# Move the first weight pair's operand sums and one token difference from the vector engine to the Pool engine, and normalise the last two token tiles one at a time

A Trainium2 kernel in raw Bass, reviewed for correctness before it was run.

## The reference

~~~python
import math
import jax
import jax.numpy as jnp
from jax import lax
import numpy as np
D_MODEL = 2048
BATCH = 1
SEQ = 512
DEPTH = 1
HEAD_DIM = D_MODEL // 16
N_HEADS_MOBA = 6
N_HEADS_FOX = 6
N_HEADS_MEM = 4
W_MOBA = N_HEADS_MOBA * HEAD_DIM
W_FOX = N_HEADS_FOX * HEAD_DIM
W_MEM = N_HEADS_MEM * HEAD_DIM
MIX_WIDTH = W_MOBA + W_FOX + W_MEM
IN_WIDTH = 4 * W_MOBA + 4 * W_FOX + N_HEADS_FOX + 2 * W_MEM
N_MEM = 256
MOBA_BLOCK = 256
MOBA_TOPK = 3
MOBA_Q_CHUNK = 16
FOX_Q_BLOCK = 128
T5_BUCKETS = 32
T5_MAX_DIST = 128
EPS = 1e-6
NEG = -1e30
kernel_name = "hybrid_moba_fox_memory_parallel_heads"
def rms_norm(x, g):
    xf = x.astype(jnp.float32)
    y = xf * lax.rsqrt(jnp.mean(xf * xf, axis=-1, keepdims=True) + EPS)
    return (y * g.astype(jnp.float32)).astype(x.dtype)
def split_heads(t, n_heads):
    b, s, _ = t.shape
    return t.reshape(b, s, n_heads, HEAD_DIM).transpose(0, 2, 1, 3)
def merge_heads(t):
    b, h, s, d = t.shape
    return t.transpose(0, 2, 1, 3).reshape(b, s, h * d)
def t5_bucket(dist):
    n = jnp.maximum(dist, 0)
    max_exact = T5_BUCKETS // 2
    nf = jnp.maximum(n, 1).astype(jnp.float32)
    large = max_exact + (jnp.log(nf / max_exact) / math.log(T5_MAX_DIST / max_exact)
                         * (T5_BUCKETS - max_exact)).astype(jnp.int32)
    large = jnp.minimum(large, T5_BUCKETS - 1)
    return jnp.where(n < max_exact, n, large)
def in_splits():
    sizes = [W_MOBA] * 4 + [W_FOX] * 4 + [N_HEADS_FOX] + [W_MEM] * 2
    return [int(v) for v in np.cumsum(sizes)[:-1]]
def moba_attention(q, k, v, rel_bias):
    b, h, s, dh = q.shape
    nb = -(-s // MOBA_BLOCK)
    pad = nb * MOBA_BLOCK - s
    k_blk = jnp.pad(k, ((0, 0), (0, 0), (0, pad), (0, 0))).reshape(b, h, nb, MOBA_BLOCK, dh)
    v_blk = jnp.pad(v, ((0, 0), (0, 0), (0, pad), (0, 0))).reshape(b, h, nb, MOBA_BLOCK, dh)
    k_mean = jnp.mean(k_blk.astype(jnp.float32), axis=3)
    scale = dh ** -0.5
    kk = max(min(MOBA_TOPK, nb - 1), 1)
    q_blk_id = jnp.arange(s) // MOBA_BLOCK
    gate = jnp.einsum('bhsd,bhnd->bhsn', q, k_mean.astype(q.dtype),
                      preferred_element_type=jnp.float32)
    past = jnp.arange(nb)[None, :] < q_blk_id[:, None]
    gate = jnp.where(past, gate, NEG)
    _, sel = lax.top_k(gate, kk)
    sel_valid = sel < q_blk_id[:, None]
    n_chunks = s // MOBA_Q_CHUNK
    q_c = q.reshape(b, h, n_chunks, MOBA_Q_CHUNK, dh).transpose(2, 0, 1, 3, 4)
    sel_c = sel.reshape(b, h, n_chunks, MOBA_Q_CHUNK, kk).transpose(2, 0, 1, 3, 4)
    val_c = sel_valid.reshape(b, h, n_chunks, MOBA_Q_CHUNK, kk).transpose(2, 0, 1, 3, 4)
    starts = jnp.arange(n_chunks, dtype=jnp.int32) * MOBA_Q_CHUNK
    b_idx = jnp.arange(b)[:, None, None, None]
    h_idx = jnp.arange(h)[None, :, None, None]
    h_idx5 = h_idx[..., None]
    blk_off = jnp.arange(MOBA_BLOCK)
    def chunk_fn(args):
        qc, selc, validc, start = args
        tq = start + jnp.arange(MOBA_Q_CHUNK)
        own = start // MOBA_BLOCK
        k_own = lax.dynamic_index_in_dim(k_blk, own, axis=2, keepdims=False)
        v_own = lax.dynamic_index_in_dim(v_blk, own, axis=2, keepdims=False)
        dist_own = tq[:, None] - (own * MOBA_BLOCK + blk_off)[None, :]
        l_own = jnp.einsum('bhqd,bhkd->bhqk', qc, k_own,
                           preferred_element_type=jnp.float32) * scale
        l_own = l_own + rel_bias[:, t5_bucket(dist_own)]
        l_own = jnp.where(dist_own >= 0, l_own, NEG)
        k_sel = k_blk[b_idx, h_idx, selc]
        v_sel = v_blk[b_idx, h_idx, selc]
        l_sel = jnp.einsum('bhqd,bhqnkd->bhqnk', qc, k_sel,
                           preferred_element_type=jnp.float32) * scale
        dist_sel = tq[None, None, :, None, None] - (selc[..., None] * MOBA_BLOCK + blk_off)
        l_sel = l_sel + rel_bias[h_idx5, t5_bucket(dist_sel)]
        l_sel = jnp.where(validc[..., None], l_sel, NEG)
        l_sel = l_sel.reshape(b, h, MOBA_Q_CHUNK, kk * MOBA_BLOCK)
        p = jax.nn.softmax(jnp.concatenate([l_sel, l_own], axis=-1), axis=-1).astype(v.dtype)
        out = jnp.einsum('bhqm,bhqmd->bhqd', p[..., :kk * MOBA_BLOCK],
                         v_sel.reshape(b, h, MOBA_Q_CHUNK, kk * MOBA_BLOCK, dh))
        out = out + jnp.einsum('bhqk,bhkd->bhqd', p[..., kk * MOBA_BLOCK:], v_own)
        return out.astype(q.dtype)
    out = lax.map(chunk_fn, (q_c, sel_c, val_c, starts))
    return out.transpose(1, 2, 0, 3, 4).reshape(b, h, s, dh)
def forgetting_attention(q, k, v, log_f):
    b, h, s, dh = q.shape
    c = jnp.cumsum(log_f, axis=-1)
    n_blk = s // FOX_Q_BLOCK
    q_c = q.reshape(b, h, n_blk, FOX_Q_BLOCK, dh).transpose(2, 0, 1, 3, 4)
    c_c = c.reshape(b, h, n_blk, FOX_Q_BLOCK).transpose(2, 0, 1, 3)
    starts = jnp.arange(n_blk, dtype=jnp.int32) * FOX_Q_BLOCK
    kpos = jnp.arange(s)
    scale = dh ** -0.5
    def blk_fn(args):
        qb, cb, start = args
        tq = start + jnp.arange(FOX_Q_BLOCK)
        l = jnp.einsum('bhqd,bhkd->bhqk', qb, k, preferred_element_type=jnp.float32) * scale
        l = l + cb[..., None] - c[:, :, None, :]
        l = jnp.where(kpos[None, :] <= tq[:, None], l, NEG)
        p = jax.nn.softmax(l, axis=-1).astype(v.dtype)
        return jnp.einsum('bhqk,bhkd->bhqd', p, v)
    out = lax.map(blk_fn, (q_c, c_c, starts))
    return out.transpose(1, 2, 0, 3, 4).reshape(b, h, s, dh)
def memory_attention(q, k, v):
    l = jnp.einsum('bhqd,bhmd->bhqm', q, k, preferred_element_type=jnp.float32) * (HEAD_DIM ** -0.5)
    p = jax.nn.softmax(l, axis=-1).astype(v.dtype)
    return jnp.einsum('bhqm,bhmd->bhqd', p, v)
def setup_inputs(seed: int = 0) -> dict:
    key = jax.random.key(seed)
    ks = jax.random.split(key, 11)
    f32 = jnp.float32
    x = jax.random.normal(ks[0], (BATCH, SEQ, D_MODEL), f32)
    mem = jax.random.normal(ks[1], (BATCH, N_MEM, D_MODEL), f32)
    w_in = jax.random.normal(ks[2], (DEPTH, D_MODEL, IN_WIDTH), f32) * D_MODEL ** -0.5
    b_forget = 2.0 + 0.5 * jax.random.normal(ks[3], (DEPTH, N_HEADS_FOX), f32)
    w_mem_kv = jax.random.normal(ks[4], (DEPTH, D_MODEL, 2 * W_MEM), f32) * D_MODEL ** -0.5
    w_out = jax.random.normal(ks[5], (DEPTH, MIX_WIDTH, D_MODEL), f32) * MIX_WIDTH ** -0.5
    g_pre = 1.0 + 0.1 * jax.random.normal(ks[6], (DEPTH, D_MODEL), f32)
    g_post = 1.0 + 0.1 * jax.random.normal(ks[7], (DEPTH, D_MODEL), f32)
    g_mem = 1.0 + 0.1 * jax.random.normal(ks[8], (DEPTH, D_MODEL), f32)
    rel_bias = 0.5 * jax.random.normal(ks[9], (N_HEADS_MOBA, T5_BUCKETS), f32)
    return {"x": x, "mem": mem, "w_in": w_in, "b_forget": b_forget, "w_mem_kv": w_mem_kv,
            "w_out": w_out, "g_pre": g_pre, "g_post": g_post, "g_mem": g_mem,
            "rel_bias": rel_bias}
def reference(x, mem, w_in, b_forget, w_mem_kv, w_out, g_pre, g_post, g_mem, rel_bias):
    for layer in range(DEPTH):
        h = rms_norm(x, g_pre[layer])
        proj = jnp.einsum('bsd,de->bse', h, w_in[layer])
        qa, ka, va, ga, qb, kb, vb, gb, fb, qm, gm = jnp.split(proj, in_splits(), axis=-1)
        out_a = moba_attention(split_heads(qa, N_HEADS_MOBA), split_heads(ka, N_HEADS_MOBA),
                               split_heads(va, N_HEADS_MOBA), rel_bias)
        log_f = jax.nn.log_sigmoid((fb + b_forget[layer]).astype(jnp.float32)).transpose(0, 2, 1)
        out_b = forgetting_attention(split_heads(qb, N_HEADS_FOX), split_heads(kb, N_HEADS_FOX),
                                     split_heads(vb, N_HEADS_FOX), log_f)
        mkv = jnp.einsum('bmd,de->bme', rms_norm(mem, g_mem[layer]), w_mem_kv[layer])
        km, vm = jnp.split(mkv, 2, axis=-1)
        out_m = memory_attention(split_heads(qm, N_HEADS_MEM), split_heads(km, N_HEADS_MEM),
                                 split_heads(vm, N_HEADS_MEM))
        y = jnp.concatenate([merge_heads(out_a) * jax.nn.silu(ga),
                             merge_heads(out_b) * jax.nn.silu(gb),
                             merge_heads(out_m) * jax.nn.silu(gm)], axis=-1)
        o = jnp.einsum('bse,ed->bsd', y, w_out[layer])
        x = x + rms_norm(o, g_post[layer])
    return x
_drawn_inputs = setup_inputs
def setup_inputs(seed=0):
    import zlib
    import numpy as np
    out = dict(_drawn_inputs(seed))
    spreads = {}
    factors = {'g_mem': 2.897}
    for name, (base, spread) in spreads.items():
        noise = np.random.default_rng([zlib.crc32(name.encode()), seed]).standard_normal(out[name].shape)
        drawn = base * np.exp(spread * noise) if base else spread * noise
        out[name] = jnp.asarray(drawn.astype(out[name].dtype))
    for name, factor in factors.items():
        out[name] = (out[name] * factor).astype(out[name].dtype)
    return out
~~~

## The kernel before

This version passed the check below.

Parts that the change does not touch are left out, as marked.

~~~python
import math
from contextlib import ExitStack
import numpy as np
import concourse.bass as bass
from concourse import mybir
F32 = mybir.dt.float32
F32R = mybir.dt.float32r
BF16 = mybir.dt.bfloat16
ALU = mybir.AluOpType
ACTF = mybir.ActivationFunctionType
AX_X = mybir.AxisListType.X
P = 128
D = 2048
S = 512
T2 = S // 2
KT = D // P
KH = KT // 2
QB = S // P
NMEM = 256
MB = NMEM // P
DH = 128
NA, NB, NM = 6, 6, 4
NAB = NA + NB
NH = NAB + NM
WG = NA * DH
SCALE = DH ** -0.5
EPS = 1e-6
NEG = -1e30
BIG = 3e38
BUCKETS, MAX_DIST = 32, 128
TABLE = 640
COL_F = 8 * WG
COL_QM = COL_F + NB
COL_GM = COL_QM + NM * DH
PW = KH * P
RAW = 6
RING = 3
OUT_RING = 5
SUMS = 3
STRIPS_MEM = 2 * NM
MEM_PIECES = 2 * STRIPS_MEM
PAIRS = NM + 2 * NAB
PRODUCTS = 7
OPERANDS = MEM_PIECES + PRODUCTS * PAIRS
PIECES = MEM_PIECES + 4 * PAIRS
OCH = D // 512
OUT_GROUPS = OCH // 2
SUBS = KH // 2
TILES = MB + QB
LAST_TILE = NAB - 1 - KH
TOK_A, TOK_B, TOK_C, TOK_D, TOK_E, TOK_F, TOK_G = range(7)
R11, R21, R22, R12 = range(4)
WHOLE = {TOK_A: 0, TOK_D: 1, TOK_F: 2}
LATE = {TOK_B: 0, TOK_C: 1, TOK_E: 2, TOK_G: 3}
Y_PART = {TOK_A: (0, 0), TOK_B: (0, 0), TOK_D: (1, 0), TOK_E: (0, 1), TOK_F: (1, 1), TOK_G: (1, 0)}
Y_ORDER = [TOK_A, TOK_D, TOK_B, TOK_C, TOK_E, TOK_G, TOK_F]
LATE_ORDER = [TOK_B, TOK_C, TOK_E, TOK_G]
PIECE_OF = {TOK_A: R11, TOK_D: R12, TOK_G: R22}
SUM_OF = {TOK_B: 0, TOK_C: 1, TOK_E: 2, TOK_F: 3}
SUM_USER = [TOK_B, TOK_C, TOK_E, TOK_F]
DRAM_SUM = {TOK_B: ((1, 0), (1, 1)), TOK_C: (None, (0, 0)), TOK_E: ((0, 0), (1, 0)), TOK_F: (None, (0, 1))}
CHAINED = {TOK_C: TOK_B, TOK_F: TOK_C}
SUM_QUARTERS = [(g, i, j) for i in (TOK_B, TOK_E, TOK_C, TOK_F) for g in (0, 1) for j in range(4)]
LOAD_AFTER = {5: 2, 6: 3, 7: 4, 9: 5}
TURN_AFTER = {3: (1, 0), 4: (1, 1), 5: (2, 0)}
TURNS = 4 * (TILES - MB)
ROOTS = 4
WARM_UP = 12
KEEP_WARM = 4
BETWEEN_HALVES = 10
SERIES = [1.0 / (2 * k + 1) for k in range(8, 0, -1)]
LOW_AT = [P * i * (i + 1) // 2 for i in range(QB - 1)]
MASK_PARTS = QB + QB - 2
def quarters_of(p):
    return [n for n in range(len(SUM_QUARTERS)) if 2 + 3 * n // 4 == p]
def operand(p, i):
    return MEM_PIECES + PRODUCTS * p + i
def piece(p, j):
    return MEM_PIECES + 4 * p + j
OUT_PRODUCTS = [(0, TOK_A), (0, TOK_D), (1, TOK_A)] + [
    (g, i) for g in range(OUT_GROUPS) for i in (TOK_B, TOK_C, TOK_E, TOK_F) + ((TOK_D,) if g else ()) + (TOK_G,)]
STEPS = [(g, i, j) for g, i in OUT_PRODUCTS for j in ((0, 2, 3, 1) if (g, i) == (0, TOK_D) else range(SUBS))]
STEP_OF = {step: n for n, step in enumerate(STEPS)}
OUT_PART = {TOK_A: (0, 0), TOK_D: (0, 1), TOK_G: (1, 1)}
LAST_STEPS = len(STEPS) - SUBS
X_AFTER = (LAST_STEPS - 5, LAST_STEPS - 1)
FINISH_DURING = {LAST_STEPS - SUBS + 1: (0, 2), LAST_STEPS - SUBS + 2: (1, 3)}
def out_operand(step):
# ... lines 89 to 95 left out
def bucket_rows():
# ... lines 97 to 100 left out
    b = np.where(dist < exact, np.maximum(dist, 0), np.minimum(large, BUCKETS - 1))
    hot = (b[None, :] == np.arange(BUCKETS)[:, None]) & (dist >= 0)[None, :]
    return np.concatenate([hot, NEG * (dist < 0)[None, :]]).astype(np.float32)
class MHead:
# ... lines 105 to 128 left out
def build(nc, x, mem, w_in, b_forget, w_mem_kv, w_out, g_pre, g_post, g_mem, rel_bias, buckets, out):
    ctx = ExitStack()
    with ctx:
        base = [(nc.sbuf_base + 31) // 32 * 32]
        def place(name, shape, dt, at=None):
            off = base[0] if at is None else at
            t = nc.alloc_sbuf_tensor_at(name, shape, dt, offset=off)
# ... lines 136 to 196 left out
        def token_operand(i):
            both = both_parts(i)
            return both[:, :, 0], both[:, :, 1]
        def token_f32(i):
            return parts_f32[:, LATE[i], :, 1] if i in LATE else whole_f32[:, WHOLE[i], :, 1]
        def mem_tile(part, kt):
# ... lines 203 to 212 left out
        def pb(name):
            return ctx.enter_context(nc.psum_tensor(name, [P, S], F32))
# ... lines 215 to 227 left out
        table_dram = nc.dram_tensor("table_dram", [NA, TABLE], F32).ap()
        toep_dram = nc.dram_tensor("toep_dram", [NA * P, S], F32).ap()
        negc_dram = nc.dram_tensor("negc_dram", [NB, S], F32).ap()
        y_dram = nc.dram_tensor("y_dram", [NH * P, S], F32).ap()
        sum_dram = {(g, i): nc.dram_tensor(f"sum_dram{g}{i}", [KH * P, S], F32).ap()
                    for g in range(OUT_GROUPS) for i in SUM_OF}
        y_dram_v = y_dram.rearrange("(e p) s -> p e s", p=P)
        def sem(name):
            return ctx.enter_context(nc.semaphore(name))
# ... lines 237 to 345 left out
        def turn_ps(pair, b):
            return mem_ps[b] if pair == 0 else tile_ps[b % 4]
        def raw_tile(m):
            return raw[:, m % RAW]
        def sum_tile(p, s):
            return sums[:, (4 * p + s) % SUMS]
        def first_taken(engine, p, half):
# ... lines 353 to 390 left out
        def _(sp):
            def load_tile(t):
                if t == 4:
                    sp.wait_ge(bank_turned, 8)
                    sp.wait_ge(squares_done, 1)
                if t == 5:
                    sp.wait_ge(mem_squared, 1)
                sp.dma_start(stage[:, t % 4], token_tile(t)).then_inc(stage_landed[t - MB], 16)
            def load_memory(half):
                cols = slice(D // 2 * half, D // 2 * (half + 1))
                for i in range(MB):
                    sp.dma_start(stage[:, i, cols], token_tile(i)[:, cols]).then_inc(mem_landed[i][half], 16)
            def load(m, src):
                before = m - RAW
                if before >= PIECES:
                    sp.wait_ge(lo_done, out_operand(STEPS[before - PIECES]) + 1)
                elif before >= MEM_PIECES:
# ... lines 408 to 410 left out
                    else:
                        sp.wait_ge(sum_done, 4 * p + (4 if j == R12 else 3))
                elif before >= 0:
                    sp.wait_ge(lo_done, before + 1)
                sp.dma_start(raw_tile(m).rearrange("p (k n) -> p k n", n=src.shape[-1]), src
                             ).then_inc(raw_landed[m % RAW], 16)
            for t in range(STRIPS_MEM):
                for half in range(2):
# ... lines 419 to 510 left out
            load_steps(X_AFTER[0], X_AFTER[1])
            sp.wait_ge(used, product_end(1, TOK_C))
            load_x(0)
            load_x(1)
# ... lines 515 to 522 left out
        def _(pe):
# ... lines 524 to 579 left out
            def turn_tiles(pair, half):
                for b in range(4 * half, 4 * half + 4):
                    n = 8 * pair + b
                    if b % 4 == 0:
                        for i in range(2):
                            if pair == 0:
                                pe.wait_ge(mem_landed[i][half], 16)
                            else:
                                pe.wait_ge(tile_scaled, 2 * (pair - 1) + i + 1)
                    if pair == 0 and b == 7:
                        pe.wait_ge(bank_taken, 1)
                    if n >= 12:
                        pe.wait_ge(bank_f32, n - 11)
                    for j in range(2):
                        kt = 2 * b + j
                        for i in range(2):
                            last = pe.transpose(turn_ps(pair, b)[:, 2 * P * j + P * i:2 * P * j + P * (i + 1)],
                                                stage[:, (2 * pair + i) % 4, P * kt:P * (kt + 1)], ident[:])
                    last.then_inc(bank_turned, 1)
            def turn_v_mem(m):
                pe.wait_ge(mem_free, NM + m + 1)
# ... lines 601 to 710 left out
            pe.wait_ge(wf_ready, 1)
            pe.wait_ge(whole_ready, 2)
            def forget_gates(which, i, cols, first=False, final=False):
                halves = token_operand(i)
# ... lines 715 to 720 left out
            forget_gates(1, TOK_D, slice(0, T2))
            pe.wait_ge(whole_ready, 3)
            forget_gates(3, TOK_F, slice(T2, S))
            turn_v_mem(NM - 1)
# ... lines 725 to 844 left out
        def _(act):
            def hi(n, dst, src):
                act.activation(dst, src, ACTF.Copy).then_inc(hi_done, 1)
            def hi_mem(n):
                act.wait_ge(raw_landed[n % RAW], 16 * (n // RAW + 1))
                if n >= RING:
                    act.wait_ge(used, n - RING + 1)
                hi(n, ring[:, n % RING, 0], raw_tile(n))
            def hi_operand(p, i):
                n = operand(p, i)
                if i in SUM_OF:
                    act.wait_ge(sum_done, 4 * p + SUM_OF[i] + 1)
                    src = sum_tile(p, SUM_OF[i])
                else:
                    m = piece(p, PIECE_OF[i])
                    act.wait_ge(raw_landed[m % RAW], 16 * (m // RAW + 1))
                    src = raw_tile(m)
                act.wait_ge(used, n - RING + 1)
                hi(n, ring[:, n % RING, 0], src)
            def hi_out(step):
                g, i, j = step
                n = out_operand(step)
                m = out_piece(step)
                act.wait_ge(raw_landed[m % RAW], 16 * (m // RAW + 1))
                at = STEP_OF[step]
                if at < RING:
# ... lines 871 to 876 left out
            def squares(t):
                if t >= MB:
                    act.wait_ge(stage_landed[t - MB], 16)
                    act.wait_ge(squares_done, t - 1)
                act.activation(waste[:], stage[:, t % 4], ACTF.Square, accum_out=sq[:, t:t + 1]
                               ).then_inc(squares_done, 1)
            def root(count, col, n=1, source=squares_done):
                act.wait_ge(source, count)
                act.activation(stat[:, 1, col:col + n], sq[:, col:col + n], ACTF.Sqrt, scale=1.0 / D, bias=eps[:]
                               ).then_inc(root_done, 1)
            def hi_memory(b0, b1):
                for b in range(b0, b1):
                    act.wait_ge(bank_turned, b + 1)
                    for j in range(2):
                        kt = 2 * b + j
# ... lines 892 to 894 left out
            def take_tokens(pair, half):
                dst = token_f32({(1, 0): TOK_B, (1, 1): TOK_G, (2, 0): TOK_E, (2, 1): TOK_F}[pair, half])
                for b in range(4 * half, 4 * half + 4):
                    act.wait_ge(bank_turned, 8 * pair + b + 1)
                    for j in range(2):
                        kt = 2 * b + j
# ... lines 901 to 908 left out
            def hi_late(i):
                if i == TOK_B:
                    act.wait_ge(used, MEM_PIECES)
                    act.wait_ge(parts_made, 1)
                if i in (TOK_C, TOK_E):
                    act.wait_ge(parts_made, 5)
                if i == TOK_G:
                    act.wait_ge(late_f32, 1)
                act.activation(late[:, LATE[i], :, 0], token_f32(i), ACTF.Copy).then_inc(late_hi, 1)
            def take_product(p, i):
                if i in (TOK_A, TOK_B, TOK_C):
# ... lines 920 to 1021 left out
            act.wait_ge(pool_consts, 2)
            act.activation(stat[:, 1, 0:1], eps[:], ACTF.Sqrt)
            act.wait_ge(gain_copied, 1)
            hi_memory(0, 2)
# ... lines 1026 to 1028 left out
            hi_memory(6, 8)
            def hi_keys(m):
                act.wait_ge(mem_free, m + 1)
                act.activation(kmv[:, 2 * m], k_mem[:], ACTF.Copy).then_inc(k_hi, 1)
            hi_mem(2)
            hi_mem(3)
            for half in range(2):
                act.wait_ge(mem_landed[0][half], 16)
            squares(0)
            hi_mem(4)
            hi_mem(5)
            act.wait_ge(mem_squared, 1)
            root(1, 0, MB)
            squares(2)
            root(2, 2)
            hi_mem(6)
            squares(3)
            root(3, 3)
            hi_mem(7)
            hi_keys(0)
            squares(4)
            hi_mem(8)
            hi_keys(1)
            hi_mem(9)
            hi_keys(2)
            take_tokens(1, 0)
            hi_mem(10)
            squares(5)
            root(5, 4, 2)
            hi_mem(11)
            hi_keys(3)
            take_tokens(1, 1)
            hi_mem(12)
            hi_mem(13)
            for i, (bank, lo_, hi_) in enumerate(table_banks):
                act.wait_ge(table_made, i + 1)
                act.activation(table[:, lo_:hi_], bank[0:NA, 0:hi_ - lo_], ACTF.Copy).then_inc(table_copied, 1)
            take_tokens(2, 0)
            hi_mem(14)
            act.wait_ge(forget_landed, 32)
            act.wait_ge(wf_cleared, 2)
            act.activation(wf[:, 0, :, 0:NB], wf_raw[:, 0:KH], ACTF.Copy, scale=-1.0)
            act.activation(wf[:, 1, :, 0:NB], wf_raw[:, KH:KT], ACTF.Copy)
            act.activation(wf[:, 2, :, 0:NB], wf_raw[:, 0:KH], ACTF.Copy)
            act.activation(wf[:, 3, :, 0:NB], wf_sum[:], ACTF.Copy).then_inc(wf_hi, 1)
            hi_mem(15)
            hi_v_mem(0)
            take_tokens(2, 1)
            hi_v_mem(1)
            hi_operand(0, 0)
# ... lines 1079 to 1081 left out
            hi_v_mem(3)
            hi_late(TOK_C)
            hi_operand(0, 2)
            def before_operand(p, i):
# ... lines 1086 to 1223 left out
            for n, (g, i, j) in enumerate(STEPS):
                if n >= LAST_STEPS:
                    continue
                if n % SUBS == SUBS - 1 and i in (TOK_A, TOK_B, TOK_C):
                    out_taken(g, i)
                for ahead in steps_ahead(n):
# ... lines 1230 to 1233 left out
                if n in FINISH_DURING:
                    m, s = FINISH_DURING[n]
                    root(m + 1, s, source=ssq_done)
            for b in range(2):
                square(1, TOK_G, b)
                root(3 + b, b, source=ssq_done)
        @block.vector
        def _(dve):
            steps = [0]
            def chain(ins):
                steps[0] += 1
                ins.then_inc(stat_step, 1)
                dve.wait_ge(stat_step, steps[0])
            def minus(dst, a_, hi_):
                return dve.tensor_tensor(dst, a_, hi_.bitcast(F32), ALU.subtract)
            def lo_mem(n):
                dve.wait_ge(hi_done, n + 1)
                minus(ring[:, n % RING, 1], raw_tile(n), ring[:, n % RING, 0]).then_inc(lo_done, 1)
            def add_weights(p, i):
                if i not in SUM_OF:
                    return
                s = SUM_OF[i]
                for j in {0: (R21, R22), 1: (R11,), 2: (R11, R21), 3: (R12,)}[s]:
                    m = piece(p, j)
                    dve.wait_ge(raw_landed[m % RAW], 16 * (m // RAW + 1))
                before = 4 * p + s - SUMS
                if before >= 0:
                    dve.wait_ge(lo_done, operand(before // 4, SUM_USER[before % 4]) + 1)
                if s == 1:
                    dve.wait_ge(sum_done, 4 * p + 1)
                elif s == 3:
                    dve.wait_ge(sum_done, 4 * p + 2)
                elif s == 0 and p > 0:
                    dve.wait_ge(sum_done, 4 * p)
                one, two = {0: (raw_tile(piece(p, R21)), raw_tile(piece(p, R22))),
                            1: (sum_tile(p, 0), raw_tile(piece(p, R11))),
                            2: (raw_tile(piece(p, R11)), raw_tile(piece(p, R21))),
                            3: (sum_tile(p, 1), raw_tile(piece(p, R12)))}[s]
                dve.tensor_tensor(sum_tile(p, s), one, two, ALU.add).then_inc(sum_done, 1)
            def lo_operand(p, i):
                n = operand(p, i)
                dve.wait_ge(hi_done, n + 1)
                src = sum_tile(p, SUM_OF[i]) if i in SUM_OF else raw_tile(piece(p, PIECE_OF[i]))
                minus(ring[:, n % RING, 1], src, ring[:, n % RING, 0]).then_inc(lo_done, 1)
            def lo_out(step):
                dve.wait_ge(hi_done, out_operand(step) + 1)
                slot = out_slot(step)
                minus(slot[:, 1], raw_tile(out_piece(step)), slot[:, 0]).then_inc(lo_done, 1)
            def rstd(count, col, meanwhile=lambda: None, n=1):
                c = slice(col, col + n)
                dve.tensor_scalar(stat[:, 0, c], sq[:, c], 1.0 / D, EPS, ALU.mult, ALU.add)
                meanwhile()
                dve.wait_ge(root_done, count)
                chain(dve.reciprocal(stat[:, 2, c], stat[:, 1, c]))
                if n == 1:
                    chain(dve.scalar_tensor_tensor(out=stat[:, 3, c], in0=stat[:, 2, c], scalar=stat[:, 2, c],
                                                   in1=stat[:, 0, c], op0=ALU.mult, op1=ALU.mult))
                else:
                    chain(dve.tensor_tensor(stat[:, 3, c], stat[:, 2, c], stat[:, 2, c], ALU.mult))
                    chain(dve.tensor_tensor(stat[:, 3, c], stat[:, 3, c], stat[:, 0, c], ALU.mult))
                chain(dve.tensor_scalar(stat[:, 3, c], stat[:, 3, c], -0.5, 1.5, ALU.mult, ALU.add))
                chain(dve.tensor_tensor(stat[:, 4, c], stat[:, 2, c], stat[:, 3, c], ALU.mult))
            def scale_tiles(root_count, t, n=1):
                dve.wait_ge(squares_done, t + n - 1)
                rstd(root_count, t, n=n)
                for i in range(t, t + n):
                    one = stage[:, i % 4]
                    dve.tensor_scalar(one, one, stat[:, 4, i:i + 1], None, ALU.mult).then_inc(tile_scaled, 1)
            def lo_memory(b0, b1):
                for b in range(b0, b1):
                    dve.wait_ge(bank_hi, b + 1)
                    for j in range(2):
                        kt = 2 * b + j
                        last = dve.scalar_tensor_tensor(
                            out=mem_tile(1, kt), in0=turn_ps(0, b)[:, T2 * j:T2 * (j + 1)],
                            scalar=gains[:, 0, kt:kt + 1], in1=mem_tile(0, kt).bitcast(F32),
                            op0=ALU.mult, op1=ALU.subtract)
                    last.then_inc(bank_taken, 1)
            def lo_whole(i):
                dve.wait_ge(whole_hi, WHOLE[i] + 1)
                if i == TOK_F:
                    dve.wait_ge(parts_made, 5)
                high, low = tok[:, WHOLE[i], :, 0], tok[:, WHOLE[i], :, 1]
                if i == TOK_A:
                    last = dve.scalar_tensor_tensor(out=low, in0=token_f32(TOK_B), scalar=-1.0, in1=high.bitcast(F32),
                                                    op0=ALU.mult, op1=ALU.subtract)
                else:
                    last = minus(low, token_f32(TOK_G if i == TOK_D else TOK_F), high)
                last.then_inc(whole_ready, 1)
            def difference_b():
                dve.wait_ge(bank_f32, TURNS - 4)
                dve.wait_ge(whole_ready, 1)
                dve.tensor_tensor(token_f32(TOK_B), token_f32(TOK_B), token_f32(TOK_E), ALU.subtract
                                  ).then_inc(parts_made, 1)
            def parts_c_e(half):
                dve.wait_ge(bank_f32, TURNS - 2 + 2 * half)
                dve.wait_ge(parts_made, 1)
                k = slice(SUBS * half, SUBS * (half + 1))
                f, b, c, e = (token_f32(i)[:, k] for i in (TOK_F, TOK_B, TOK_C, TOK_E))
                dve.tensor_tensor(c, f, b, ALU.add).then_inc(parts_made, 1)
                dve.tensor_tensor(e, e, f, ALU.subtract).then_inc(parts_made, 1)
            def lo_late(i):
                dve.wait_ge(late_hi, LATE_ORDER.index(i) + 1)
                minus(late[:, LATE[i], :, 1], token_f32(i), late[:, LATE[i], :, 0]).then_inc(late_ready, 1)
            def gated(head):
                dve.wait_ge(pv_done, head.hh + 1)
# ... lines 1340 to 1343 left out
                dve.scalar_tensor_tensor(out=ybuf[:], in0=bank[:], scalar=0.5, in1=gate[:], op0=ALU.mult,
                                         op1=ALU.mult).then_inc(y_raw, 1)
            def take_product(p, i):
                parts = slice(0, 2 if packed(p) else 1)
# ... lines 1348 to 1360 left out
            def merge(p, i):
# ... lines 1362 to 1365 left out
                if i != TOK_G and (p - NM) % 2:
# ... lines 1367 to 1369 left out
                    dst = vT[:, T2 * half:T2 * (half + 1)]
                dve.tensor_tensor(dst, high, low, ALU.add).then_inc(merged, 1)
            def first_strip(p, i):
                if p >= NM and (p - NM) % 2:
# ... lines 1374 to 1378 left out
                dve.scalar_tensor_tensor(out=q[:, 1, cols], in0=bank[:, 0:T2], scalar=SCALE, in1=q[:, 0, cols].bitcast(F32),
                                         op0=ALU.mult, op1=ALU.subtract).then_inc(q_ready, 1)
            def second_strip(p, i):
                late = i == TOK_E
# ... lines 1383 to 1394 left out
                dve.scalar_tensor_tensor(out=gate[:, cols], in0=gate[:, cols], scalar=1.0, in1=src, op0=ALU.add,
                                         op1=ALU.mult).then_inc(gate_ready, 1)
            def copy_v_mem(t):
                dve.wait_ge(used, 2 * t + 2)
                if t > NM:
                    dve.wait_ge(v_turned, t - NM)
                dve.tensor_tensor(vT[:, 0:NMEM], mem_strip(t), rstd_mem[:], ALU.mult).then_inc(mem_free, 1)
            def lo_v(count, lo_, src, hi_):
                dve.wait_ge(v_hi, count + 1)
# ... lines 1404 to 1406 left out
            def row_max(head, i):
                dve.wait_ge(scores_done, head.scores + i + 1)
                if head.memory:
# ... lines 1410 to 1412 left out
                    dve.wait_ge(max_done, 2 * head.m + i + 1)
                    dve.tensor_scalar(negmax[:, two], rowmax[:, two], -1.0, None, ALU.mult).then_inc(negmax_ready, 1)
                    return
                n = P * (i + 1)
# ... lines 1417 to 1427 left out
            def invert(head, pair):
                dve.wait_ge(exp_done, head.scores + (pair + 1 if head.memory else 2 * pair + 2))
                two = slice(2 * pair, 2 * pair + 2)
                dve.reciprocal(rinv[:, two], rowsum[:, two]).then_inc(rinv_ready, 1)
            def lo_pt(head, g):
                dve.wait_ge(pt_hi, head.pt + g + 1)
# ... lines 1434 to 1445 left out
            def take_keys(m):
                dve.wait_ge(used, 2 * m + 2)
                if m > 0:
                    dve.wait_ge(k_taken, m)
                dve.tensor_tensor(k_mem[:], mem_strip(m), rstd_mem[:], ALU.mult).then_inc(mem_free, 1)
            def lo_keys(m):
                dve.wait_ge(k_hi, m + 1)
                minus(kmv[:, 2 * m + 1], k_mem[:], kmv[:, 2 * m]).then_inc(k_taken, 1)
            lo_mem(2)
            lo_mem(3)
            for half in range(2):
                dve.wait_ge(mem_landed[1][half], 16)
            dve.tensor_tensor_reduce(waste_mem[:], stage[:, 1], stage[:, 1], 1.0, 0.0, ALU.mult, ALU.add,
                                     sq[:, 1:2]).then_inc(mem_squared, 1)
            lo_mem(4)
            dve.wait_ge(mem_squared, 1)
            dve.wait_ge(squares_done, 1)
            rstd(1, 0, lambda: lo_mem(5), MB)
            for i in range(MB):
                dve.tensor_scalar(rstd_diag[:, i], ident[:], stat[:, 4, i:i + 1], None, ALU.mult).then_inc(diag_ready, 1)
            dve.wait_ge(rstd_spread, 1)
            chain(dve.tensor_copy(rstd_mem[:], c_ps[:, 0:NMEM]))
            take_keys(0)
            lo_mem(6)
            scale_tiles(2, 2)
            lo_mem(7)
            scale_tiles(3, 3)
            lo_keys(0)
            take_keys(1)
            lo_mem(8)
            lo_keys(1)
            take_keys(2)
            lo_mem(9)
            lo_keys(2)
            take_keys(3)
            lo_mem(10)
            lo_whole(TOK_A)
            lo_mem(11)
            scale_tiles(4, 4, 2)
            lo_keys(3)
            dve.wait_ge(forget_landed, 32)
            dve.tensor_tensor(wf_sum[:], wf_raw[:, 0:KH], wf_raw[:, KH:KT], ALU.add).then_inc(wf_cleared, 1)
            copy_v_mem(NM)
            lo_mem(12)
            lo_mem(13)
            lo_whole(TOK_D)
            copy_v_mem(NM + 1)
            lo_mem(14)
            difference_b()
            dve.wait_ge(wf_hi, 1)
            dve.wait_ge(wf_cleared, 2)
            dve.scalar_tensor_tensor(out=wf[:, 0, :, 32:32 + NB], in0=wf_raw[:, 0:KH], scalar=-1.0,
                                     in1=wf[:, 0, :, 0:NB].bitcast(F32), op0=ALU.mult, op1=ALU.subtract)
            minus(wf[:, 1, :, 32:32 + NB], wf_raw[:, KH:KT], wf[:, 1, :, 0:NB])
            minus(wf[:, 2, :, 32:32 + NB], wf_raw[:, 0:KH], wf[:, 2, :, 0:NB])
            minus(wf[:, 3, :, 32:32 + NB], wf_sum[:], wf[:, 3, :, 0:NB]).then_inc(wf_ready, 1)
            lo_mem(15)
            lo_v_mem(0)
            parts_c_e(0)
            copy_v_mem(NM + 2)
            parts_c_e(1)
            lo_whole(TOK_F)
            lo_v_mem(1)
            copy_v_mem(NM + 3)
            lo_operand(0, 0)
            add_weights(0, 1)
            lo_v_mem(2)
            lo_late(TOK_B)
            lo_operand(0, 1)
            lo_v_mem(3)
            add_weights(0, 2)
            dve.wait_ge(parts_made, 5)
            dve.tensor_tensor(token_f32(TOK_G), token_f32(TOK_G), token_f32(TOK_C), ALU.subtract).then_inc(late_f32, 1)
            lo_operand(0, 2)
            lo_late(TOK_C)
            def forget_series(n):
                z, e, s2, p = fbuf[:, 0], fbuf[:, 1], fbuf[:, 2], fbuf[:, 3]
                last = len(SERIES) + 3
                if n > last:
                    return
                dve.wait_ge(f_series, n + 1)
                if n == 0:
                    dve.tensor_tensor(e, e, p, ALU.mult).then_inc(f_series, 1)
                elif n == 1:
                    dve.tensor_tensor(s2, e, e, ALU.mult).then_inc(f_series, 1)
                elif n == 2:
                    dve.tensor_scalar(p, s2, SERIES[0], None, ALU.mult).then_inc(f_series, 1)
                elif n < last - 1:
                    dve.scalar_tensor_tensor(out=p, in0=p, scalar=SERIES[n - 2], in1=s2, op0=ALU.add, op1=ALU.mult
                                             ).then_inc(f_series, 1)
                elif n == last - 1:
                    dve.scalar_tensor_tensor(out=p, in0=p, scalar=1.0, in1=e, op0=ALU.add, op1=ALU.mult
                                             ).then_inc(f_series, 1)
                else:
                    dve.wait_ge(f_pool, 4)
                    dve.tensor_tensor(z, p, z, ALU.subtract).then_inc(f_parts, 1)
            def before_operand(p, i):
                head = head_before(p)
                if i == TOK_E:
                    take_product(p, i)
                if i in (TOK_D, TOK_F, TOK_G) and packed(p):
                    merge(p, i)
                if head is not None and not head.memory and p == head.pair_g:
                    if i == 3:
                        invert(head, 0)
                    if i == 6:
                        invert(head, 1)
            def after_operand(p, i):
# ... lines 1554 to 1563 left out
                if p == 0 and i == TOK_E:
                    dve.wait_ge(f_low, 1)
                    dve.scalar_tensor_tensor(out=fbuf[:, 0], in0=f_ps[0:NB, :], scalar=bfor[:, 0:1], in1=fbuf[:, 1],
                                             op0=ALU.add, op1=ALU.add).then_inc(f_z, 1)
                if p == 1 and i == TOK_G:
                    dve.wait_ge(f_den, 1)
# ... lines 1570 to 1572 left out
                if p == NM - 1 and i == TOK_G:
                    dve.wait_ge(f_parts, 1)
                    dve.tensor_tensor_scan(fbuf[:, 1], fbuf[:, 3], fbuf[:, 0], 0.0, ALU.add, ALU.add).then_inc(f_scan, 1)
                head = head_before(p)
                if head is not None and head.memory:
# ... lines 1578 to 1610 left out
            def lo_y(i, count, e0=0, e1=KH):
# ... lines 1612 to 1617 left out
                return minus(low, whole, high)
            def add_y(i, one, two, op):
                dve.tensor_tensor(token_f32(i), token_f32(one), token_f32(two), op).then_inc(y_sum, 1)
            def last_gated():
                dve.wait_ge(pv_done, NH)
# ... lines 1623 to 1628 left out
            def y_work(n):
# ... lines 1630 to 1653 left out
                if n == 11:
                    dve.wait_ge(y_sum, 3)
                    lo_y(TOK_C, 6).then_inc(y_ready, 1)
                if n == 12:
                    add_y(TOK_E, TOK_E, TOK_F, ALU.subtract)
# ... lines 1659 to 1664 left out
            def gain(g, i, b):
# ... lines 1666 to 1671 left out
                src = o if i == TOK_E else result_bank(g, i, b)[:]
                dve.tensor_tensor(o, src, gpost[:, S * n:S * (n + 1)], ALU.mult).then_inc(o_gained, 1)
            def out_taken(g, i):
                if i == TOK_C:
# ... lines 1676 to 1696 left out
            def finish(m, s, meanwhile):
                dve.wait_ge(part_done, max(n for n, r in enumerate(results) if r[2] == s) + 1)
                dve.tensor_reduce(sq[:, s:s + 1], part[:, s], AX_X, ALU.add).then_inc(ssq_done, 1)
                dve.wait_ge(ssq_done, m + 1)
                rstd(ROOTS + 1 + m, s, meanwhile)
                dve.wait_ge(xres_landed[s], 16)
                for j in range(OCH):
                    o = result_tile(s, j)
                    dve.wait_ge(o_gained, [r[2:] for r in results].index((s, j)) + 1)
                    dve.scalar_tensor_tensor(out=o, in0=o, scalar=stat[:, 4, s:s + 1], in1=xres[s][:, S * j:S * (j + 1)],
                                             op0=ALU.mult, op1=ALU.add).then_inc(final_done, 1)
            lo_out(STEPS[3])
            for n, (g, i, j) in enumerate(STEPS):
# ... lines 1710 to 1719 left out
                if n in FINISH_DURING:
                    finish(*FINISH_DURING[n], lambda: None)
            gain(1, TOK_D, 0)
            gain(1, TOK_D, 1)
            finish(2, 0, lambda: gain(1, TOK_G, 0))
            finish(3, 1, lambda: gain(1, TOK_G, 1))
        @block.gpsimd
        def _(pool):
            pool.memset(waste[:, 0:S], 0.0).then_inc(pool_consts, 1)
            pool.memset(ident[:], 0.0).then_inc(f_pool, 1)
            pool.memset(eps[:], EPS).then_inc(pool_consts, 1)
            pool.memset(ones[:], 1.0).then_inc(pool_consts, 1)
            pool.memset(mask[:], 0.0).then_inc(f_pool, 1)
            pool.wait_ge(f_pool, 2)
            pool.affine_select(out=ident[:], in_=ident[:], compare_op=ALU.not_equal, fill=1.0, base=0,
                               pattern=[[-1, P]], channel_multiplier=1).then_inc(pool_consts, 1)
            pool.affine_select(out=mask[:], in_=mask[:], compare_op=ALU.is_ge, fill=NEG, base=0,
                               pattern=[[-1, P]], channel_multiplier=1).then_inc(pool_consts, 1)
            steps = [2]
            def chain(ins):
                steps[0] += 1
                ins.then_inc(f_pool, 1)
                pool.wait_ge(f_pool, steps[0])
            pool.wait_ge(bank_turned, 16)
            pool.memset(wf[:].bitcast(F32), 0.0).then_inc(wf_cleared, 1)
            z, e, s2, p = fbuf[:, 0], fbuf[:, 1], fbuf[:, 2], fbuf[:, 3]
            pool.wait_ge(f_z, 1)
            chain(pool.tensor_scalar(s2, z, 0.0, 2.0, ALU.min, ALU.mult))
            pool.tensor_tensor(s2, s2, z, ALU.subtract).then_inc(f_neg, 1)
            chain(pool.tensor_scalar(z, z, 0.0, None, ALU.min))
            pool.wait_ge(f_exp, 1)
            pool.tensor_scalar(p, e, 2.0, None, ALU.add).then_inc(f_den, 1)
            def add_quarter(n):
                g, i, j = SUM_QUARTERS[n]
                pool.wait_ge(sum_copied[n % 2], 16 * (n // 2 + 1))
                if n > 0:
                    pool.wait_ge(sum_added, 16 * n)
                pool.dma_start(rows_of(sum_dram[g, i], j), rows_of(w_out_block(g, *DRAM_SUM[i][1]), j),
                               accum_op=ALU.add).then_inc(sum_added, 16)
            def mask_bias(a):
                pool.wait_ge(bias_landed, 16 * (a + 1))
                pool.tensor_tensor(bias[:, S - P:S], bias[:, S - P:S], mask[:], ALU.add).then_inc(bias_masked, 1)
                for i in range(QB - 1):
                    diagonal = slice(LOW_AT[i] + P * i, LOW_AT[i] + P * (i + 1))
                    pool.tensor_tensor(bias_low[:, diagonal], bias[:, P * i:P * (i + 1)], mask[:], ALU.add
                                       ).then_inc(bias_masked, 1)
                for i in range(1, QB - 1):
                    pool.tensor_copy(bias_low[:, LOW_AT[i]:LOW_AT[i] + P * i], bias[:, 0:P * i]
                                     ).then_inc(bias_masked, 1)
            for p in range(PAIRS):
# ... lines 1770 to 1774 left out
_INS = ["x", "mem", "w_in", "b_forget", "w_mem_kv", "w_out", "g_pre", "g_post", "g_mem", "rel_bias"]
def kernel(**inputs):
# ... lines 1777 to 1782 left out
    for name in _INS + ["buckets"]:
        a = bucket_rows() if name == "buckets" else _np.ascontiguousarray(inputs[name])
        arrays[f"in_{name}_dram"] = a
        args.append(nc.dram_tensor(f"in_{name}_dram", a.shape, _mybir.dt.from_np(a.dtype), kind="ExternalInput").ap())
    args.append(nc.dram_tensor("out_dram", (1, S, D), _mybir.dt.float32, kind="ExternalOutput").ap())
# ... lines 1788 to 1791 left out
~~~

## The change

The vector engine is the busy engine while the memory phase hands over to the first weight pair. This version gives the first three weight sums of pair 0 and the token difference G − C to the Pool engine, which is idle then, with semaphore waits for their inputs. It also splits the joint normalisation of token tiles 4 and 5 into two single steps, so that tile 4 can be scaled earlier. `ROOTS` goes from 4 to 5 to match the extra root.

~~~diff
--- before.py
+++ after.py
@@ -63,9 +63,9 @@
 SUM_QUARTERS = [(g, i, j) for i in (TOK_B, TOK_E, TOK_C, TOK_F) for g in (0, 1) for j in range(4)]
 LOAD_AFTER = {5: 2, 6: 3, 7: 4, 9: 5}
 TURN_AFTER = {3: (1, 0), 4: (1, 1), 5: (2, 0)}
 TURNS = 4 * (TILES - MB)
-ROOTS = 4
+ROOTS = 5
 WARM_UP = 12
 KEEP_WARM = 4
 BETWEEN_HALVES = 10
 SERIES = [1.0 / (2 * k + 1) for k in range(8, 0, -1)]
@@ -1046,16 +1046,17 @@
             root(3, 3)
             hi_mem(7)
             hi_keys(0)
             squares(4)
+            root(4, 4)
             hi_mem(8)
             hi_keys(1)
             hi_mem(9)
             hi_keys(2)
             take_tokens(1, 0)
             hi_mem(10)
             squares(5)
-            root(5, 4, 2)
+            root(5, 5)
             hi_mem(11)
             hi_keys(3)
             take_tokens(1, 1)
             hi_mem(12)
@@ -1252,8 +1253,10 @@
             def add_weights(p, i):
                 if i not in SUM_OF:
                     return
                 s = SUM_OF[i]
+                if p == 0 and s < SUMS:
+                    return
                 for j in {0: (R21, R22), 1: (R11,), 2: (R11, R21), 3: (R12,)}[s]:
                     m = piece(p, j)
                     dve.wait_ge(raw_landed[m % RAW], 16 * (m // RAW + 1))
                 before = 4 * p + s - SUMS
@@ -1261,9 +1264,9 @@
                     dve.wait_ge(lo_done, operand(before // 4, SUM_USER[before % 4]) + 1)
                 if s == 1:
                     dve.wait_ge(sum_done, 4 * p + 1)
                 elif s == 3:
-                    dve.wait_ge(sum_done, 4 * p + 2)
+                    dve.wait_ge(sum_done, 4 * p + (2 if p else SUMS))
                 elif s == 0 and p > 0:
                     dve.wait_ge(sum_done, 4 * p)
                 one, two = {0: (raw_tile(piece(p, R21)), raw_tile(piece(p, R22))),
                             1: (sum_tile(p, 0), raw_tile(piece(p, R11))),
@@ -1292,14 +1295,13 @@
                     chain(dve.tensor_tensor(stat[:, 3, c], stat[:, 2, c], stat[:, 2, c], ALU.mult))
                     chain(dve.tensor_tensor(stat[:, 3, c], stat[:, 3, c], stat[:, 0, c], ALU.mult))
                 chain(dve.tensor_scalar(stat[:, 3, c], stat[:, 3, c], -0.5, 1.5, ALU.mult, ALU.add))
                 chain(dve.tensor_tensor(stat[:, 4, c], stat[:, 2, c], stat[:, 3, c], ALU.mult))
-            def scale_tiles(root_count, t, n=1):
-                dve.wait_ge(squares_done, t + n - 1)
-                rstd(root_count, t, n=n)
-                for i in range(t, t + n):
-                    one = stage[:, i % 4]
-                    dve.tensor_scalar(one, one, stat[:, 4, i:i + 1], None, ALU.mult).then_inc(tile_scaled, 1)
+            def scale_tile(t):
+                dve.wait_ge(squares_done, t)
+                rstd(t, t)
+                one = stage[:, t % 4]
+                dve.tensor_scalar(one, one, stat[:, 4, t:t + 1], None, ALU.mult).then_inc(tile_scaled, 1)
             def lo_memory(b0, b1):
                 for b in range(b0, b1):
                     dve.wait_ge(bank_hi, b + 1)
                     for j in range(2):
@@ -1466,23 +1468,24 @@
             dve.wait_ge(rstd_spread, 1)
             chain(dve.tensor_copy(rstd_mem[:], c_ps[:, 0:NMEM]))
             take_keys(0)
             lo_mem(6)
-            scale_tiles(2, 2)
+            scale_tile(2)
             lo_mem(7)
-            scale_tiles(3, 3)
+            scale_tile(3)
             lo_keys(0)
             take_keys(1)
             lo_mem(8)
             lo_keys(1)
             take_keys(2)
             lo_mem(9)
             lo_keys(2)
             take_keys(3)
+            scale_tile(4)
             lo_mem(10)
             lo_whole(TOK_A)
             lo_mem(11)
-            scale_tiles(4, 4, 2)
+            scale_tile(5)
             lo_keys(3)
             dve.wait_ge(forget_landed, 32)
             dve.tensor_tensor(wf_sum[:], wf_raw[:, 0:KH], wf_raw[:, KH:KT], ALU.add).then_inc(wf_cleared, 1)
             copy_v_mem(NM)
@@ -1507,16 +1510,12 @@
             lo_whole(TOK_F)
             lo_v_mem(1)
             copy_v_mem(NM + 3)
             lo_operand(0, 0)
-            add_weights(0, 1)
             lo_v_mem(2)
             lo_late(TOK_B)
             lo_operand(0, 1)
             lo_v_mem(3)
-            add_weights(0, 2)
-            dve.wait_ge(parts_made, 5)
-            dve.tensor_tensor(token_f32(TOK_G), token_f32(TOK_G), token_f32(TOK_C), ALU.subtract).then_inc(late_f32, 1)
             lo_operand(0, 2)
             lo_late(TOK_C)
             def forget_series(n):
                 z, e, s2, p = fbuf[:, 0], fbuf[:, 1], fbuf[:, 2], fbuf[:, 3]
@@ -1741,8 +1740,22 @@
                 ins.then_inc(f_pool, 1)
                 pool.wait_ge(f_pool, steps[0])
             pool.wait_ge(bank_turned, 16)
             pool.memset(wf[:].bitcast(F32), 0.0).then_inc(wf_cleared, 1)
+            def add_first(s, one, two):
+                pool.tensor_tensor(sum_tile(0, s), one, two, ALU.add).then_inc(sum_done, 1)
+            pool.wait_ge(bank_turned, 4 * TILES)
+            for j in (R11, R21, R22):
+                m = piece(0, j)
+                pool.wait_ge(raw_landed[m % RAW], 16 * (m // RAW + 1))
+            add_first(0, raw_tile(piece(0, R21)), raw_tile(piece(0, R22)))
+            pool.wait_ge(sum_done, 1)
+            add_first(1, sum_tile(0, 0), raw_tile(piece(0, R11)))
+            pool.wait_ge(parts_made, 5)
+            pool.wait_ge(whole_ready, 2)
+            pool.tensor_tensor(token_f32(TOK_G), token_f32(TOK_G), token_f32(TOK_C), ALU.subtract).then_inc(late_f32, 1)
+            pool.wait_ge(sum_done, 2)
+            add_first(2, raw_tile(piece(0, R11)), raw_tile(piece(0, R21)))
             z, e, s2, p = fbuf[:, 0], fbuf[:, 1], fbuf[:, 2], fbuf[:, 3]
             pool.wait_ge(f_z, 1)
             chain(pool.tensor_scalar(s2, z, 0.0, 2.0, ALU.min, ALU.mult))
             pool.tensor_tensor(s2, s2, z, ALU.subtract).then_inc(f_neg, 1)
~~~

## The check

The check is the build for the chip, then a run in the instruction-level simulator with its race detector on. The run must end, and the outputs must be finite and agree with the reference within bounds. The ways it can end:

A. it passes
B. a data race: two accesses to the same memory (SBUF, PSUM or DRAM) that nothing orders, a PSUM bank conflict among them
C. a semaphore race: a wait that different increments can meet, or an increment or clear that is not ordered with a wait and can change what the wait sees
D. deadlock or hang: instructions wait on each other for ever, whether the build finds the cycle, the simulator stops, or the run times out
E. NaN or inf turns up in an output or on the way
F. wrong values: finite, but they differ from the reference by more than the check allows
G. a read of memory that was never written or still holds another tile's data, or an access out of bounds
H. the build refuses the kernel: no space, an operand or instruction that the hardware rules do not allow, or a check of the builder such as low-precision accumulation
I. the chip stops the program with an error

## The review, before the run

**Least trusted: token part C, read by Pool and overwritten by DVE.** `token_f32(i)` is `parts_f32[:, LATE[i], :, 1]`. `lo_late` writes `late[:, LATE[i], :, 1]` from `token_f32(i)`. The indices match, so this looks like an in-place update of one buffer through two views, though the allocation lines are not shown. A separate copy would hardly fit: `late`, the whole tokens, `raw`, `ring` and `stage` already come to about 192 KiB per partition. So `lo_late(TOK_C)` replaces the fp32 values of C by their low part.

Before the change, DVE ran G − C and then `lo_late(TOK_C)`. Now Pool does the subtraction after `parts_made >= 5` and `whole_ready >= 2`, and increments `late_f32`. The waits that lead DVE to `lo_late(TOK_C)` are these:
- `late_hi >= 2`. This comes from ACT's `hi_late(TOK_C)`, which waits only on `parts_made >= 5`.
- `lo_operand(0, 2)`, which needs `hi_done >= 19`. ACT's `hi_operand(0, 2)` waits for `sum_done >= 2`. Pool raises that value with `add_first(1, ...)`, which it issues before the subtraction.

The only wait on `late_f32` shown is ACT's `hi_late(TOK_G)`, which is last in `LATE_ORDER`. Nothing therefore orders Pool's read of C before DVE's write. The author did protect G against `lo_whole(TOK_D)` with `whole_ready`, but C has no matching wait.

**Raw slot of piece R11.** Piece 16 sits in raw slot 4, and load 22 reuses that slot. The visible `else` branch makes SP wait for `sum_done, 4 * p + (4 if j == R12 else 3)`, which is 3 here if R11 takes that branch; the lines that select it are hidden. Before, the third sum came from DVE after `lo_operand(0, 0)`, so 3 implied that the hi and lo reads of R11 were over. Pool's third sum follows only `parts_made >= 5`, which DVE raises before `lo_operand(0, 0)`. This is probably a second unordered pair, DMA write against ACT and DVE reads. R21 is read only by sums 0 and 2, so it is covered.

**Sums.** Pool raises `sum_done` to 1, 2, 3. DVE's sum for F waits for `SUMS` = 3 and raises it to 4, and pair 1 starts at `sum_done >= 4`. The early return covers s = 0, 1, 2, so no sum is made twice. Reuse of sum slot 0 waits for `lo_done` of operand B, and Pool's own read of it is covered by `sum_done >= 3`. Pool's read after its own write is guarded by `sum_done, 1`. DVE's `lo_operand(0, 1)` sees the sum through ACT's `hi_done`.

**Pool inputs.** `bank_turned` reaches 3 pairs × 8 = 24 = `4 * TILES`, so that wait can be met. The thresholds for pieces 16, 17 and 18 are 48, 48 and 64. Load 18 needs `lo_done >= 13`, which does not depend on Pool's new work. No cycle appears: `f_z` comes later, and ACT's wait for the first sum depends on earlier work, DVE's and PE's included. If `sums` overlays `stage`, the wait for 24 turns covers it.

**Norm steps.** `squares_done` is t after `squares(t)` for t = 2 to 5. `root_done` is 2, 3, 4, 5 after the matching roots, which is what `rstd(t, t)` waits for. `tile_scaled` still runs 1 to 4 and matches PE's waits. ACT issues `root(4, 4)` before `hi_mem(8)` and `root(5, 5)` before `hi_mem(11)`, so DVE cannot stall there. The finishing roots give 6 to 9 and match `ROOTS + 1 + m`. The single-column path already served tiles 2 and 3.

**Operands and numerics.** Pool touches only SBUF in the new code, and the fp32 arithmetic is the same. If the timing happened to be kind the values would be right, but a detector that works from ordering should still report the pair on C.

A 11%, B 80%, C 2%, D 2%, E 0.5%, F 3%, G 0.5%, H 0.5%, I 0.5%.

Forecast: B

## The result

The version failed with a data race.

~~~text
RaceCondition: Single-core race (core 0)
WRITE(raw_51) without proper synchronization with prior op READ(raw_51) which is DVE instruction #97, but this WRITE is only synchronized with DVE instructions through #93. The current op is SDMA packets on HWDGE queue of SP (qSPDynamicHW) engines 0,1,2,3,4,5,6,7,8,9,10,11,12,13,14,15 (#35 on engine 0).
Prior Instruction I-8970 : DVE TensorTensor wait:S[hi_done]>=17 out=[dt.float32r@ring_52_set+3072:[[6144, 128], [1, 1024]]] in=[dt.float32@raw_51_set+4096:[[6144, 128], [1, 1024]], dt.float32@ring_52_set+2048:[[6144, 128], [1, 1024]]] op=AluOpType.subtract  update:S[lo_done]++1
Current Instruction I-167 :  SP DMACopy wait:S[sum_done]>=3 out=[dt.float32@raw_51_set+4096:[[6144, 128], [128, 8], [1, 128]]] in=[dt.float32@in_w_in_dram_set+7352966:[[7174, 128], [918272, 8], [1, 128]]] queue=qSPDynamicHW mode=Copy oob_is_err=True cce_op=AluOpType.bypass single_packet=False ant_dge_precooked=True  update:S[raw_landed4]+=16
Prior Instruction Traceback:
  File 
~~~

## The repair

A later version passed the same check. Against the failing version:

~~~diff
--- before.py
+++ after.py
@@ -404,18 +404,20 @@
                 before = m - RAW
                 if before >= PIECES:
                     sp.wait_ge(lo_done, out_operand(STEPS[before - PIECES]) + 1)
                 elif before >= MEM_PIECES:
                     p, j = divmod(before - MEM_PIECES, 4)
                     if j == R22:
                         sp.wait_ge(lo_done, operand(p, TOK_G) + 1)
                     else:
                         sp.wait_ge(sum_done, 4 * p + (4 if j == R12 else 3))
+                        if p == 0 and j == R11:
+                            sp.wait_ge(lo_done, operand(0, TOK_A) + 1)
                 elif before >= 0:
                     sp.wait_ge(lo_done, before + 1)
                 sp.dma_start(raw_tile(m).rearrange("p (k n) -> p k n", n=src.shape[-1]), src
                              ).then_inc(raw_landed[m % RAW], 16)
             for t in range(STRIPS_MEM):
                 for half in range(2):
                     if t == 0:
                         load_memory(half)
                     load(2 * t + half, w_kv_v[:, KH * half:KH * (half + 1), P * t:P * (t + 1)])
@@ -1330,18 +1332,20 @@
             def parts_c_e(half):
                 dve.wait_ge(bank_f32, TURNS - 2 + 2 * half)
                 dve.wait_ge(parts_made, 1)
                 k = slice(SUBS * half, SUBS * (half + 1))
                 f, b, c, e = (token_f32(i)[:, k] for i in (TOK_F, TOK_B, TOK_C, TOK_E))
                 dve.tensor_tensor(c, f, b, ALU.add).then_inc(parts_made, 1)
                 dve.tensor_tensor(e, e, f, ALU.subtract).then_inc(parts_made, 1)
             def lo_late(i):
                 dve.wait_ge(late_hi, LATE_ORDER.index(i) + 1)
+                if i == TOK_C:
+                    dve.wait_ge(late_f32, 1)
                 minus(late[:, LATE[i], :, 1], token_f32(i), late[:, LATE[i], :, 0]).then_inc(late_ready, 1)
             def gated(head):
                 dve.wait_ge(pv_done, head.hh + 1)
                 dve.wait_ge(gate_ready, 2 * (head.hh + 1))
                 if head.hh > 0:
                     dve.wait_ge(y_stored, 16 * head.hh)
                 bank = pt_ps[0]
                 dve.scalar_tensor_tensor(out=ybuf[:], in0=bank[:], scalar=0.5, in1=gate[:], op0=ALU.mult,
                                          op1=ALU.mult).then_inc(y_raw, 1)
~~~

## Which parts matter

Each of these was run through the same check:

- only the part of the repair at lines 413 to 413 (from `elif before >= 0:`) of the failing version: failed with a data race ("RaceCondition: Single-core race (core 0) / WRITE(late_50) without proper synchronization with prior op READ(parts_f32_82) which is Pool instruction #16, but this WRITE is only synchronized with Pool instructions through #15. / Prior Instruction I-11137 :  PL TensorTensor wait:S[whole_ready]>=2 out=[dt.float32@parts_f32_82_set+12544:[[16384, 128], [512, 8], [1, 256]]] in=[dt.float32@parts_f32_82_set+12544:[[16384, 128], [512, 8], [1, 256]], dt.float32@parts_f32_82_set+4352:[[16384, 128], [512, 8], [1, 256]]] op=AluOpType.subtract  update:S[late_f32]++1")
- only the part of the repair at lines 1339 to 1339 (from `minus(late[:, LATE[i], :, 1], token_f32(i), late[:, LATE[i], :, 0]).th`) of the failing version: failed with a data race, as before

## Why

**The reported race.** Piece R11 of pair 0 is `piece(0, R11)` = 16, in raw slot 16 % 6 = 4. The message agrees: `raw_51_set+4096` is slot 4 of slots that hold 1024 elements each. The prior read waits for `hi_done>=17`, so it is `lo_operand(0, 0)`, whose operand number is 16. It subtracts the high part from `raw_tile(piece(0, R11))`.

The overwriting DMA is load 22, which reuses slot 4 because `before = m - RAW` = 16. The repair's context shows its guard: `sp.wait_ge(sum_done, 4 * p + (4 if j == R12 else 3))`, here `sum_done >= 3`.

Before the change, the first three increments all came from DVE: `add_weights(0, 1)` and `add_weights(0, 2)`, which stood after `lo_operand(0, 0)`, and the sum for `TOK_E`, whose call is among the lines left out. So `sum_done >= 3` also meant that the low-part read was over. It covered ACT's high-part read too, since `lo_operand(0, 0)` waits for that.

After the change, the third increment is Pool's `add_first(2, ...)`. The latest DVE point that Pool has waited for by then is `parts_made >= 5`, raised in `parts_c_e(1)`. DVE's order from there is `lo_whole(TOK_F)`, `lo_v_mem(1)`, `copy_v_mem(NM + 3)`, `lo_operand(0, 0)`. The message has the read at DVE instruction #97 and synchronization only through #93. The gap of four fits those four steps if `lo_v_mem` is one instruction; its definition is left out.

**A second race behind it.** Pool's `token_f32(TOK_G) - token_f32(TOK_C)` reads C's fp32 values. `lo_late(TOK_C)` on DVE overwrites them, because `parts_f32` and `late` share memory. The run with only the raw wait added fits this pair: it names a write of `late_50` against Pool's subtraction, one of whose reads is at `parts_f32_82_set+4352`, which is 1 × 4096 + 256, part C. The printed part of the message does not show the writing instruction, but the wait added in `lo_late` for C cured the failure. DVE reaches `lo_late(TOK_C)` through `hi_done` for operand 18. ACT converts that operand after `sum_done >= 2`, which Pool raises just before the subtraction. That is consistent with the message's "#16" against "through #15". The old code had the subtraction and `lo_late(TOK_C)` on one engine, in that order.

**What the repair does.**
- `sp.wait_ge(lo_done, operand(0, TOK_A) + 1)` makes load 22 wait for `lo_done >= 17`: 16 from the memory pieces and one from `lo_operand(0, 0)`. Since that instruction waits for `hi_done >= 17`, ACT's read of slot 4 is covered as well.
- `dve.wait_ge(late_f32, 1)` in `lo_late`, for C only, makes DVE wait for Pool's subtraction.

Both order the overwrite after the reads, so they are cures and do not merely silence the check. The part runs show that both are needed. With the first alone, the run fails on C; with the second alone, it fails as before; together they pass.

The changes to `ROOTS`, `root(4, 4)`, `root(5, 5)` and `scale_tile` stay as they were in the passing version and have no part in the fault.

**Not settled.** No run shows whether the detector would also have reported ACT's read of slot 4. Nor does any show whether either race would have changed a value in this simulation.

## On a chip

It could do harm on a chip. If Pool's third sum ended early, the load could overwrite R11 before DVE or ACT had read it, and if DVE ran ahead of Pool, G would be formed from C's low part; both would give finite wrong values with no error. This rests on the code and on the Trainium skill's "Trainium Architecture — The Big Picture", which says the engines run independently and that unsynchronised access to the same memory is a real hazard; no run shows how often the timing would go wrong.

## The review in hindsight

The forecast was right, and both races were found. The deciding step was to ask what the old DVE program order had implied and whether Pool's increment still implied it. For the raw slot this is the sentence "Pool's third sum follows only `parts_made >= 5`, which DVE raises before `lo_operand(0, 0)`", which is the tool's message in other words.

The ranking was less good. The review called the pair on C the least trusted and closed with "a detector that works from ordering should still report the pair on C". The detector reported the raw slot first, which the review had called "probably a second unordered pair". The branch that picks the guard was among the lines left out, so that hedge was fair. The pair on C was confirmed by the run in which only the raw wait was added.

## What to carry to other kernels

When work moves from one engine to another, list every wait on a semaphore that the moved instruction raises, and ask which earlier reads and writes that wait used to cover through the old engine's program order. Here `sum_done >= 3` kept its count but no longer meant that DVE's and ACT's reads of the slot were over. Then list every buffer that the moved instruction reads or writes, and find the conflicting accesses before and after it on the old engine, views under another name included; each now needs a wait unless another one already orders it. One change can open several such gaps, and here the checker named one per run.
